# A change to a kernel

A Trainium2 kernel in raw Bass. Each change is traced through the code before it is run; then its result is given, and at the end why.

## The inputs

From the reference program:

~~~python
D_MODEL = 1024
BATCH = 1
SEQ = 2048
DEPTH = 1
NORM_EPS = 1e-6
D_MIX = 2 * D_MODEL
GLA_HEADS = 4
GLA_DK = D_MODEL // (2 * GLA_HEADS)
GLA_DV = D_MODEL // GLA_HEADS
GLA_KEY = GLA_HEADS * GLA_DK
GLA_VAL = GLA_HEADS * GLA_DV
GLA_GATE_RANK = 16
GLA_TAU = 16.0
GLA_CHUNK = 64
SSD_INNER = D_MIX - GLA_VAL
SSD_HEAD_DIM = 64
SSD_HEADS = SSD_INNER // SSD_HEAD_DIM
SSD_GROUPS = 2
SSD_STATE = 128
SSD_CONV = 4
SSD_CHUNK = 128
SSD_CONV_DIM = SSD_INNER + 2 * SSD_GROUPS * SSD_STATE
PROJ_SIZES = (GLA_KEY, GLA_KEY, GLA_VAL, GLA_VAL, GLA_GATE_RANK,
              SSD_INNER, SSD_CONV_DIM, SSD_HEADS)
D_PROJ = sum(PROJ_SIZES)
PROJ_SPLITS = tuple(sum(PROJ_SIZES[:i + 1]) for i in range(len(PROJ_SIZES) - 1))
kernel_name = "hybrid_gla_ssd_parallel_heads"
_drawn_inputs = setup_inputs
def setup_inputs(seed: int = 0) -> dict:
    key = jax.random.key(seed)
    ks = jax.random.split(key, 20)
    f32 = jnp.float32
    nrm = lambda k, shape, s: jax.random.normal(k, shape, f32) * s
    dt0 = jnp.exp(jax.random.uniform(ks[10], (DEPTH, SSD_HEADS), f32,
                                     np.log(1e-3).astype(np.float32), np.log(1e-1).astype(np.float32)))
    return {
        "x": nrm(ks[0], (BATCH, SEQ, D_MODEL), 1.0),
        "c": nrm(ks[1], (BATCH, D_MODEL), 1.0),
        "ada_w": nrm(ks[2], (DEPTH, D_MODEL, 3 * D_MODEL), D_MODEL ** -0.5),
        "ada_b": nrm(ks[3], (DEPTH, 3 * D_MODEL), 0.01),
        "pre_norm_w": 1.0 + nrm(ks[4], (DEPTH, D_MODEL), 0.1),
        "w_in": nrm(ks[5], (DEPTH, D_MODEL, D_PROJ), D_MODEL ** -0.5),
        "gla_gate_w2": nrm(ks[6], (DEPTH, GLA_GATE_RANK, GLA_KEY), GLA_GATE_RANK ** -0.5),
        "gla_gate_b": nrm(ks[7], (DEPTH, GLA_KEY), 0.1),
        "gla_norm_w": 1.0 + nrm(ks[8], (DEPTH, GLA_DV), 0.1),
        "conv_w": nrm(ks[9], (DEPTH, SSD_CONV, SSD_CONV_DIM), SSD_CONV ** -0.5),
        "conv_b": nrm(ks[11], (DEPTH, SSD_CONV_DIM), 0.01),
        "dt_bias": dt0 + jnp.log(-jnp.expm1(-dt0)),
        "a_log": jnp.log(jax.random.uniform(ks[12], (DEPTH, SSD_HEADS), f32, 1.0, 16.0)),
        "d_skip": 1.0 + nrm(ks[13], (DEPTH, SSD_HEADS), 0.1),
        "ssd_norm_w": 1.0 + nrm(ks[14], (DEPTH, SSD_INNER), 0.1),
        "w_out": nrm(ks[15], (DEPTH, D_MIX, D_MODEL), D_MIX ** -0.5),
        "post_norm_w": 1.0 + nrm(ks[16], (DEPTH, D_MODEL), 0.1),
    }
def setup_inputs(seed=0):
    import zlib
    import numpy as np
    out = dict(_drawn_inputs(seed))
    spreads = {}
    factors = {'ada_b': 4.112, 'conv_b': 8.0, 'd_skip': 20.717}
    for name, (base, spread) in spreads.items():
        noise = np.random.default_rng([zlib.crc32(name.encode()), seed]).standard_normal(out[name].shape)
        drawn = base * np.exp(spread * noise) if base else spread * noise
        out[name] = __import__('jax').numpy.asarray(drawn.astype(out[name].dtype))
    for name, factor in factors.items():
        out[name] = (out[name] * factor).astype(out[name].dtype)
    return out
~~~

## The kernel

This version passes the check below. Parts that the changes do not touch are left out, as marked.

~~~python
from contextlib import ExitStack
import concourse.bass as bass
from concourse import mybir
F32 = mybir.dt.float32
F32R = mybir.dt.float32r
BF16 = mybir.dt.bfloat16
I32 = mybir.dt.int32
ALU = mybir.AluOpType
ACT = mybir.ActivationFunctionType
P = 128
HI, LO = 0, 1
PASSES = ((HI, HI), (HI, LO), (LO, HI))
# ... lines 13 to 16 left out
def build(nc, x, c, ada_w, ada_b, pre_norm_w, w_in, gla_gate_w2, gla_gate_b, gla_norm_w, conv_w, conv_b,
          dt_bias, a_log, d_skip, ssd_norm_w, w_out, post_norm_w, out):
    _, T, D = x.shape
    KT = D // P
    RANK, KEY = gla_gate_w2.shape[1:]
    DK = P
    GH = KEY // DK
    DV = gla_norm_w.shape[1]
    VAL = GH * DV
    SH = dt_bias.shape[1]
    SP_ = ssd_norm_w.shape[1] // SH
    INNER = SH * SP_
    TAPS, CONV = conv_w.shape[1:]
    NS = P
    G = (CONV - INNER) // (2 * NS)
    HG = SH // G
# ... lines 33 to 36 left out
    assert DK ** -0.5 * (2 * DK) ** 0.5 > 1 and DV == 2 * P and D == 1024 and SH == RANK == 16
    CQ, CK, CV = 0, KEY, 2 * KEY
    CG = CV + VAL
    CR = CG + VAL
    CZ = CR + RANK
    CX = CZ + INNER
    CD = CX + CONV
# ... lines 44 to 49 left out
    w_rows = w_in[0].rearrange("(k p) n -> p k n", p=P)
    h_d = nc.dram_tensor("h", (NB, P, KT, B1), F32, kind="Internal").ap()
    dt_d = nc.dram_tensor("step_sizes", (SH, T), F32, kind="Internal").ap()
    ac_d = nc.dram_tensor("step_sums", (NB2, SH, B2), F32, kind="Internal").ap()
# ... lines 54 to 60 left out
    with ExitStack() as whole:
        ps = whole.enter_context(nc.psum_tensor("ps", [P, 8, 512], F32))
        ident = whole.enter_context(nc.sbuf_tensor("ident", [P, P], F32))
        with nc.sbuf_tensor("late_w", [P, 6, KT * 2 * P], F32) as late_w:
# ... lines 65 to 67 left out
        with nc.sbuf_tensor("ada", [P, 2, KT, D], F32) as ada:
# ... lines 69 to 74 left out
        with ExitStack() as parts:
            tok = parts.enter_context(nc.sbuf_tensor("tok", [P, T // P, 4, SH], F32))
            conv_col = parts.enter_context(nc.sbuf_tensor("conv_col", [P, TAPS, CONV // P], F32))
            convb_col = parts.enter_context(nc.sbuf_tensor("convb_col", [P, CONV // P], F32))
            d_row = parts.enter_context(nc.sbuf_tensor("d_row", [P, SH], F32))
            ssd_norm_col = parts.enter_context(nc.sbuf_tensor("ssd_norm_col", [P, G * XT], F32))
            attention = front(nc, whole, x, c, ada_w, ada_b, pre_norm_w, post_norm_w, w_rows, dt_bias, a_log, gla_gate_w2, gla_gate_b,
                  gla_norm_w, conv_w, conv_b, d_skip, ssd_norm_w, ps, ident, tok, conv_col, convb_col, d_row,
                  ssd_norm_col, w, w_raw, ada, hl, h_d, dt_d, ac_d, gate_d, y_d, ssd_column, T, D, KT, GH, DK, DV, RANK,
                  SH, TAPS, CQ, CK, CV, CG, CR, CD, CH, B1, NB, TB, B2, w_out, w_sum_d)
# ... lines 85 to 88 left out
            recurrence = ssd(nc, whole, attention[5], y_stored, unit_done, h_ready, xd_ready, w_rows, w_sum_d, conv_col, convb_col, d_row,
# ... lines 90 to 128 left out
def front(nc, sems, x, c, ada_w, ada_b, pre_norm_w, post_norm_w, w_rows, dt_bias, a_log, gla_gate_w2, gla_gate_b, gla_norm_w,
          conv_w, conv_b, d_skip, ssd_norm_w, ps, ident, tok, conv_col, convb_col, d_row, ssd_norm_col, w, w_raw, ada, hl, h_d,
          dt_d, ac_d, gate_d, y_d, ssd_column, T, D, KT, GH, DK, DV, RANK, SH, TAPS, CQ, CK, CV, CG, CR, CD, CH, B1, NB,
# ... lines 132 to 135 left out
    R0 = 32
    RC = R0 + SH
    L0 = 64
# ... lines 139 to 144 left out
    HK = KT // 2
# ... lines 146 to 154 left out
    with ExitStack() as ctx:
        def sb(name, shape, dt=F32):
            return ctx.enter_context(nc.sbuf_tensor(name, shape, dt))
        def sem(name):
            return sems.enter_context(nc.semaphore(name))
# ... lines 160 to 163 left out
        w2 = sb("w2", [P, GH * DK], F32R)
        gb = sb("gb", [P, GH])
        x_sb = sb("x_sb", [P, TB, D])
        with ExitStack() as head:
            x_full = head.enter_context(nc.sbuf_tensor("x_full", [P, 2, B1], F32))
            wg = head.enter_context(nc.sbuf_tensor("wg", [P, KT, P], F32R))
            code_lo = head.enter_context(nc.sbuf_tensor("code_lo", [RC, B1], F32))
            code_raw = head.enter_context(nc.sbuf_tensor("code_raw", [RC, B1], F32))
        late = sb("late", [P, 3, D])
        dtb = sb("dtb", [RC, 1])
# ... lines 174 to 186 left out
        with ExitStack() as early:
            first_full = early.enter_context(nc.sbuf_tensor("first_full", [P, KT, B1], F32))
            ada_sum = early.enter_context(nc.sbuf_tensor("ada_sum", [P, 2, D], F32))
            wg_raw = early.enter_context(nc.sbuf_tensor("wg_raw", [P, KT, RC], F32))
# ... lines 191 to 213 left out
        w2_raw = code_raw[0:RANK]
# ... lines 215 to 229 left out
        consts_ready = sem("f_consts"); loads = sem("f_loads"); c_loaded = sem("f_c_loaded")
        cols_loaded = sem("f_cols_loaded"); late_cols_loaded = sem("f_late_cols_loaded");
        ada_loaded = [sem(f"f_ada_loaded{i}") for i in range(KT)]
# ... lines 233 to 237 left out
        even_ready = sem("f_even_ready"); odd_ready = sem("f_odd_ready"); h_hi = sem("f_h_hi"); h_low = sem("f_h_low")
        first_stored = sem("f_first_stored"); h_stored = [sem(f"f_h_stored{i}") for i in range(2)]
        again_hi = sem("f_again_hi"); again_low = sem("f_again_low")
        gate_w_hi = sem("f_gate_w_hi"); gate_w_ready = sem("f_gate_w_ready")
# ... lines 242 to 264 left out
        def full(m, k):
            return first_full[:, k, :] if m == 0 else x_full[:, k % 2, :]
        def full_ready(eng, m, k):
            wait(eng, odd_ready if k % 2 else even_ready, m * (KT // 2) + k // 2 + 1)
        def sync(sp, part):
            def load_ada(j, r):
                src = ada_w[0, r * P:(r + 1) * P, 0:2 * D].rearrange("p (s n) -> p s n", s=2)
                sp.dma_start(ada[:, j, r, :].rearrange("p (s n) -> p s n", s=2), src[:, :, j * HK * P:(j + 1) * HK * P]
                             ).then_inc(ada_loaded[j * HK + r // 2], 16)
# ... lines 274 to 278 left out
            def load_w(h, u):
                wait(sp, w_ready, h * U + u - 1)
                src = column(h, u) if h < GH else ssd_column(0, u)
                sp.dma_start(w_raw[:, u % 2], w_rows[:, :, src:src + P]).then_inc(raw_loaded[u % 2], 16)
# ... lines 283 to 285 left out
            def store_dt(b):
                sp.wait_ge(code_raw_ready, b + 1)
                sp.dma_start(dt_d[:, b * B1:(b + 1) * B1], code_raw[R0:RC, :]).then_inc(dt_stored, 16)
# ... lines 289 to 310 left out
            def main():
                sp.dma_start(c_col[:, :], c.rearrange("a (k p) -> p (a k)", p=P), allow_slow_non_contiguous=True).then_inc(c_loaded, 16)
# ... lines 313 to 326 left out
                for n in range(STEPS):
# ... lines 328 to 335 left out
                    if n == SIZES_AT:
                        sp.wait_ge(dt_stored, 16 * NB)
                        for j in range(T // B2):
                            sp.dma_start(dt_x[j * SH:(j + 1) * SH, :], dt_d[:, j * B2:(j + 1) * B2]
# ... lines 340 to 375 left out
            sp.wait_ge(y_stored, 48 * STEPS)
            for i in range(2):
                sp.wait_ge(h_stored[i], (NB - 1) * (KT // 2) * 16)
            sp.wait_ge(dt_stored, 16 * NB)
        def gpsimd(pool):
            pool.dma_start(ada_col[:, :], ada_b[0, 0:2 * D].rearrange("(k p) -> p k", p=P), allow_slow_non_contiguous=True).then_inc(cols_loaded, 16)
            pool.dma_start(pre_col[:, :], pre_norm_w[0].rearrange("(k p) -> p k", p=P), allow_slow_non_contiguous=True).then_inc(cols_loaded, 16)
            pool.memset(ident[:, :], 0.0).then_inc(consts_ready, 1)
            pool.memset(causal[:, :], 1.0).then_inc(consts_ready, 1)
            pool.memset(ones[:, :], 1.0).then_inc(consts_ready, 1)
            pool.memset(neg_half[:, :], -0.5).then_inc(consts_ready, 1)
            pool.memset(wg_raw[:, :, RANK:R0], 0.0).then_inc(consts_ready, 1)
            pool.memset(dtb[:, :], 0.0).then_inc(consts_ready, 1)
            pool.wait_ge(consts_ready, 6)
            pool.affine_select(out=ident[:, :], in_=ident[:, :], compare_op=ALU.not_equal, fill=1.0,
# ... lines 391 to 404 stand in the diff
                pool.dma_start(gb[:, :], gla_gate_b[0].rearrange("(h p) -> p h", p=P), allow_slow_non_contiguous=True).then_inc(loads, 16)
                pool.dma_start(norm_col[:, :], gla_norm_w[0].rearrange("(k p) -> p k", p=P), allow_slow_non_contiguous=True).then_inc(loads, 16)
            def load_late_cols():
                for t in range(TAPS):
                    pool.dma_start(conv_col[:, t, :], conv_w[0, t].rearrange("(k p) -> p k", p=P), allow_slow_non_contiguous=True).then_inc(late_cols_loaded, 16)
                pool.dma_start(convb_col[:, :], conv_b[0].rearrange("(k p) -> p k", p=P), allow_slow_non_contiguous=True).then_inc(late_cols_loaded, 16)
                pool.dma_start(d_row[:, :], d_skip[0].partition_broadcast(P)).then_inc(late_cols_loaded, 16)
                pool.dma_start(ssd_norm_col[:, :], ssd_norm_w[0].rearrange("(k p) -> p k", p=P), allow_slow_non_contiguous=True).then_inc(late_cols_loaded, 16)
                for j in range(T // B2):
                    pool.dma_start(a_col[j * SH:(j + 1) * SH, :], a_log.rearrange("a h -> h a"), allow_slow_non_contiguous=True).then_inc(a_loaded, 16)
            def x_rstds(b):
                pool.wait_ge(xms_ready, b * TB + TB)
                wait(pool, xn_ready, b * TB)
                pool.tensor_scalar(x_mse[:, :], x_ms[:, :], EPS, None, ALU.add).then_inc(xmse_ready, 1)
                pool.wait_ge(xmse_ready, b + 1)
                pool.tensor_tensor(x_rstd[:, :], x_mse[:, :], neg_half[:, :], ALU.pow).then_inc(xrstd_ready, 1)
            def rstd_of(m):
                pool.wait_ge(ms_ready, m + 1)
                pool.tensor_scalar(mse[:, :], ms[:, :], EPS, None, ALU.add).then_inc(mse_ready, 1)
                pool.wait_ge(mse_ready, m + 1)
                wait(pool, on_ready, m)
                pool.tensor_tensor(rstd[:, :], mse[:, :], neg_half[:, 0:1], ALU.pow).then_inc(rstd_ready, 1)
            def out_sum(f, i):
                if i == 0:
                    pool.wait_ge(rows_loaded, 32 + 16 * f + 16)
                to, a, b, op = ((4, 1, 3, ALU.subtract), (5, 0, 1, ALU.add), (1, 0, 3, ALU.add), (3, 2, 3, ALU.add),
                                (2, 2, 0, ALU.subtract))[i]
                if i == 2:
                    pool.wait_ge(out_summed, 5 * f + 2)
                if i > 2:
# ... lines 435 to 440 stand in the diff
                    rstd_of((n - 1) * TB)
                if n == SUMS_AT:
                    for i in range(5):
                        out_sum(0, i)
                if n + 1 < NB:
                    x_rstds(n + 1)
                if n == 0:
                    load_late_cols()
                if n == GATE_AT:
                    pool.wait_ge(dt_step, 12)
                    pool.memset(gate_sum, 0.0).then_inc(gate_step, 1)
                if n > 0:
                    for t in range(1, TB):
                        rstd_of((n - 1) * TB + t)
# ... lines 455 to 468 left out
        def scalar(act):
# ... lines 470 to 478 left out
            def free_full(eng, m, k):
                wait(eng, h_low, m * KT + k - 1)
                wait(eng, h_stored[k % 2], ((m - 1) * (KT // 2) + k // 2) * 16)
            def first_copy(k):
                act.wait_ge(turned, k + 1)
                act.activation(first_full[:, k, :], ps[:, FIRST_TURNS[k % 4], :], ACT.Copy).then_inc(first_raw, 1)
            def even_full(m, k, raw):
                if m > 0:
                    act.wait_ge(turned, m * KT + k + 1)
                    free_full(act, m, k)
                act.activation(full(m, k), raw, ACT.Identity, scale=gain[:, k:k + 1],
                               bias=mod[:, 0, k:k + 1]).then_inc(even_ready, 1)
            def high(m, k):
                full_ready(act, m, k)
                if k == 0:
# ... lines 494 to 499 stand in the diff
                act.activation(code_lo[:, :], ps[L0:L0 + RC, CODES, :], ACT.Copy).then_inc(code_lo_ready, 1)
            def code_high(m):
                act.wait_ge(code_raw_ready, m + 1)
                if m == 0:
                    act.wait_ge(consts_ready, 12)
                cols = slice(m * B1, (m + 1) * B1)
                act.activation(code[0:RANK, cols], code_raw[0:RANK, :], ACT.Copy).then_inc(code_hi, 1)
                act.activation(code[L0:L0 + RANK, cols], code_raw[0:RANK, :], ACT.Copy).then_inc(code_hi, 1)
            def w_high(h, u):
                act.wait_ge(raw_loaded[u % 2], (h * (U // 2) + u // 2 + 1) * 16)
                wait(act, unit_done, (h * NB - 1) * U + (u + 1 if u < UV else U))
                dst = part(u, HI) if h < GH else w[:, u, :, HI, :]
                act.activation(dst, w_raw[:, u % 2], ACT.Copy).then_inc(w_hi, 1)
            def gate_in(n):
                h = n // NB
                act.wait_ge(gates_done, n + 1)
                if n == 0:
                    act.wait_ge(loads, 96)
# ... lines 518 to 528 left out
            def evacuate(n, u):
# ... lines 530 to 539 left out
                act.activation(dst, ps[:, PROJ + u % 2, :], ACT.Copy).then_inc(unit_out, 1)
# ... lines 541 to 553 left out
            def again_high(n, q):
# ... lines 555 to 558 left out
                if n < STEPS:
                    act.activation(hl[:, n % 2, ks, HI, :], raw, ACT.Copy).then_inc(again_hi, 1)
                else:
                    act.activation(hl_ssd[:, 0, ks, HI, :], raw[:, :, 0:B2], ACT.Copy)
                    act.activation(hl_ssd[:, 1, ks, HI, :], raw[:, :, B2:B1], ACT.Copy).then_inc(again_hi, 1)
            def kt_copy(r, t):
# ... lines 565 to 567 left out
                act.activation(k_tok[:, :], k_turned, ACT.Copy).then_inc(kt_ready, 1)
            def normed(r, t, between=None):
# ... lines 570 to 579 left out
                act.activation(o_n[:, :], ps[:, O, 0:DV], ACT.Copy, scale=rstd[:, :]).then_inc(on_ready, 1)
# ... lines 581 to 649 left out
                    if i in W_SLOTS and s == NB - 1:
                        w_high(h + 1, W_SLOTS.index(i))
                    if m < NB:
                        if i in (1, 2) and m > 1:
                            for t in ((1, 2), (3,))[i - 1]:
                                x_square(m, t)
                        if i >= 5:
                            high(m, i - 5)
                        if i >= 4 and i % 2 == 0:
                            even_full(m, i - 4, ps[:, X_TURNS[i % 2], :])
                    if m >= NB and i in H_SLOTS:
                        again_high(m, H_SLOTS.index(i))
            act.wait_ge(c_loaded, 16)
            act.activation(c_act[:, :], c_col[:, :], ACT.Silu).then_inc(c_ready, 1)
# ... lines 664 to 675 stand in the diff
            for k in range(KT):
                first_copy(k)
            w_high(0, 0)
            w_high(0, 1)
            for k in range(0, KT, 2):
                act.wait_ge(gain_ready, k // HK + 1)
                if k == 0:
# ... lines 683 to 689 stand in the diff
            code_part(0)
            evacuate(0, 0)
            evacuate(0, 1)
            code_high(0)
            act.wait_ge(xrstd_ready, 2)
            for t in range(2, TB):
                act.activation(x_sb[:, t, :], x_sb[:, t, :], ACT.Copy, scale=x_rstd[:, t:t + 1]).then_inc(xn_ready, 1)
            w_high(0, 3)
            for n in range(STEPS):
                step(n)
            m = (STEPS - 1) * TB
            act.wait_ge(small_stored, 32 + KT * 16)
            act.wait_ge(kt_done, m + 1)
            act.activation(k_all, ps[:, LEFT, :], ACT.Copy).then_inc(kt_ready, 1)
# ... lines 704 to 712 left out
            for t in range(0, TB, 2):
                act.activation(o_all[:, t, :], ps[:, LAST_O[t], 0:DV], ACT.Copy,
                               scale=x_rstd[:, t:t + 1]).then_inc(on_ready, 1)
        def vector(dve):
# ... lines 717 to 719 left out
                    dve.tensor_scalar(x_sb[:, t, :], x_sb[:, t, :], x_rstd[:, t:t + 1], None,
                                      ALU.mult).then_inc(xn_ready, 1)
            def odd_full(m, k, raw):
                if m > 0:
                    dve.wait_ge(turned, m * KT + k + 1)
                    wait(dve, h_low, m * KT + k - 1)
                    wait(dve, h_stored[k % 2], ((m - 1) * (KT // 2) + k // 2) * 16)
                dve.tensor_scalar(full(m, k), raw, gain[:, k:k + 1], mod[:, 0, k:k + 1],
                                  ALU.mult, ALU.add).then_inc(odd_ready, 1)
            def low(m, k):
                dve.wait_ge(h_hi, m * KT + k + 1)
                dve.tensor_tensor(hl[:, m % 2, k, LO, :], full(m, k), hl[:, m % 2, k, HI, :].bitcast(F32),
                                  ALU.subtract).then_inc(h_low, 1)
            def code_sum(m):
                dve.wait_ge(code_lo_ready, m + 1)
                if m == 0:
                    dve.wait_ge(loads, 64)
                wait(dve, code_ready, m)
                wait(dve, dt_stored, m * 16)
                dve.scalar_tensor_tensor(out=code_raw[:, :], in0=ps[0:RC, CODES, :], scalar=dtb[:, :],
                                         in1=code_lo[:, :], op0=ALU.add, op1=ALU.add).then_inc(code_raw_ready, 1)
            def code_low(m):
                dve.wait_ge(code_hi, 2 * m + 2)
                cols = slice(m * B1, (m + 1) * B1)
                dve.tensor_tensor(code[R0:R0 + RANK, cols], code_raw[0:RANK, :], code[0:RANK, cols].bitcast(F32),
                                  ALU.subtract).then_inc(code_ready, 1)
            def again_lows(n, q):
                dve.wait_ge(again_hi, (n - NB) * (KT // 2) + q + 1)
                ks = slice(2 * q, 2 * q + 2)
                raw = x_sb[:, q, :].rearrange("p (k n) -> p k n", k=2)
                if n < STEPS:
                    last = dve.tensor_tensor(hl[:, n % 2, ks, LO, :], raw, hl[:, n % 2, ks, HI, :].bitcast(F32),
                                             ALU.subtract)
                else:
                    for b in range(2):
                        last = dve.tensor_tensor(hl_ssd[:, b, ks, LO, :], raw[:, :, b * B2:(b + 1) * B2],
                                                 hl_ssd[:, b, ks, HI, :].bitcast(F32), ALU.subtract)
                last.then_inc(again_low, 1)
            def w_low(h, u):
                dve.wait_ge(w_hi, h * U + u + 1)
                hi, lo = (part(u, HI), part(u, LO)) if h < GH else (w[:, u, :, HI, :], w[:, u, :, LO, :])
                dve.tensor_tensor(lo, w_raw[:, u % 2], hi.bitcast(F32), ALU.subtract).then_inc(w_ready, 1)
            def gate_sums(n):
                dve.wait_ge(soft_step, n * 3 + 3)
                dve.scalar_tensor_tensor(out=xg[:, :], in0=xg[:, :], scalar=0.0, in1=soft[:, :],
                                         op0=ALU.min, op1=ALU.subtract).then_inc(loga_ready, 1)
# ... lines 766 to 771 left out
            def differences(n):
# ... lines 773 to 775 left out
                dve.tensor_tensor(e_mid[:, :].rearrange("p (t n) -> p t n", n=P),
                                  cb[:, :, CH - 1:CH].broadcast_to([P, TB, P]), cb, ALU.subtract)
                dve.tensor_tensor(e_end[:, :].rearrange("p (t n) -> p t n", n=P),
                                  cb[:, :, P - 1:P].broadcast_to([P, TB, P]), cb, ALU.subtract).then_inc(d_ready, 1)
# ... lines 780 to 807 left out
            def gated(r, t):
                m = r * TB + t
                dve.wait_ge(ot_done, m + 1)
                if r == 0 and t == 0:
                    dve.wait_ge(loads, 96)
# ... lines 813 to 822 left out
            def difference(done):
                dve.wait_ge(y_ready, done)
                dve.tensor_tensor(y_diff[:, :, :, :], y[:, 1::2], y[:, 0::2], ALU.subtract).then_inc(diff_ready, 1)
            def step(n):
                h, s = n // NB, n % NB
                m = n + 1
                for i in range(4 if n == 0 else 0, 3 * TB):
# ... lines 830 to 832 left out
                    if n < NB and i == 0:
                        low(n, KT - 1)
# ... lines 835 to 855 left out
                    if m < NB:
                        if i == 3 and m > 1:
                            x_normed(m)
                        if i >= 5:
                            low(m, i - 5)
                        if i >= 4 and i % 2 == 1:
                            odd_full(m, i - 4, ps[:, X_TURNS[i % 2], :])
# ... lines 863 to 873 left out
            def size_sums():
# ... lines 875 to 886 left out
                dve.tensor_tensor(dt_last.rearrange("p (t n) -> p t n", n=P),
                                  tiles[:, :, P - 1:P].broadcast_to([P, B2 // P, P]), tiles,
                                  ALU.subtract).then_inc(dt_step, 1)
            def sizes_out():
                dve.wait_ge(dt_step, 10)
                by_tile = tok[:, :, :, :].rearrange("p (j c) q h -> p c j q h", c=B2 // P)
                for j in range(B2 // P):
                    for q in range(4):
                        last = dve.tensor_copy(by_tile[:, j, :, q, :], ps[:, LEFT + j, q * P:(q + 1) * P]
                                               .rearrange("p (j h) -> p j h", h=SH))
# ... lines 897 to 909 left out
            def add_ada(j, r):
                dve.wait_ge(ada_loaded[j * HK + r // 2], 32)
# ... lines 912 to 914 left out
                else:
                    dve.wait_ge(sum_ready, j * (KT - OWN[0]) + r - OWN[j])
                    dve.scalar_tensor_tensor(out=ada_sum[:, j, :], in0=ada[:, j, r, :], scalar=c_act[:, r:r + 1],
                                             in1=ada_sum[:, j, :], op0=ALU.mult, op1=ALU.add).then_inc(sum_ready, 1)
            def gains(j):
                ks = slice(j * HK, (j + 1) * HK)
                dve.wait_ge(mod_done, j + 1)
                dve.tensor_copy(mod[:, :, ks], ps[:, MODS[j], 0:KT].rearrange("p (s k) -> p s k", s=2)).then_inc(mod_ready, 1)
                dve.wait_ge(mod_ready, j + 1)
                dve.scalar_tensor_tensor(out=gain[:, ks], in0=mod[:, 1, ks], scalar=1.0, in1=pre_col[:, ks],
                                         op0=ALU.add, op1=ALU.mult).then_inc(gain_ready, 1)
                dve.wait_ge(gain_ready, j + 1)
            def first_pair(k):
                odd_full(0, k + 1, first_full[:, k + 1, :])
# ... lines 929 to 940 stand in the diff
            gains(0)
            dve.wait_ge(first_raw, KT)
            odd_full(0, 1, first_full[:, 1, :])
            w_low(0, 0)
            low(0, 0)
            w_low(0, 1)
            low(0, 1)
            first_pair(2)
# ... lines 949 to 956 stand in the diff
            code_low(0)
            w_low(0, 3)
            for n in range(STEPS):
                step(n)
            m = (STEPS - 1) * TB
            dve.wait_ge(att_cleared, 1)
            dve.wait_ge(att_done, m + 1)
            for t in range(TB):
                cols = slice(t * P, (t + 1) * P)
                dve.copy_predicated(att_all[:, cols], causal[:, :].bitcast(I32), ps[:, LEFT + 1, cols]
                                    ).then_inc(att_ready, 1)
            for t in range(TB - 1):
                dve.wait_ge(kv_done, m + 1 + t // 2)
                dve.wait_ge(state_ready, m + t)
# ... lines 971 to 989 left out
            difference(m + 2)
        def tensor(pe, part):
            def mods_row(j, r):
                pe.wait_ge(ada_loaded[j * HK + r // 2], 32)
                for f in range(KT):
                    pe.matmul(ps[:, MODS[j], f:f + 1], ada[:, j, r, f * P:(f + 1) * P], c_act[:, r:r + 1], start=False,
                              stop=False)
            def mods_start(j):
                bias = ada_col[:, :].rearrange("p (s k) -> p s k", s=2)[:, :, j * HK:(j + 1) * HK]
                pe.matmul(ps[:, MODS[j], 0:KT].rearrange("p (s k) -> p s k", s=2), ident[:, :], bias, start=True, stop=False)
            def mods(j):
                pe.wait_ge(sum_ready, (j + 1) * KT - sum(OWN[:j + 1]))
                for f in range(KT):
                    mm = pe.matmul(ps[:, MODS[j], f:f + 1], ada_sum[:, j, f * P:(f + 1) * P], ones[:, 0:1], start=False,
# ... lines 1004 to 1013 stand in the diff
                    if k == KT - 1:
                        mm.then_inc(unit_done, 1)
            def turn_x(m, k, bank):
                for t in range(TB):
                    mm = pe.transpose(ps[:, bank, t * P:(t + 1) * P], x_sb[:, t, k * P:(k + 1) * P], ident[:, :])
# ... lines 1019 to 1025 stand in the diff
                    mm = pe.matmul(ps[:, CODES, :], wg[:, k, :], hl[:, m % 2, k, p, :], start=(k == 0 and p == HI),
                                   stop=(k == KT - 1 and p == LO))
                if k == KT - 1:
                    mm.then_inc(codes_done, 1)
            def half_unit(n, u, half):
                h, par = n // NB, n % 2
                if half == 0:
                    pe.wait_ge(w_ready, h * U + (u + 1 if u < UV else U))
                    wait(pe, unit_out, n * U + u - 1)
                if u < UV:
                    for k in range(half * KT // 2, (half + 1) * KT // 2):
                        if u == 0 and 0 < n < NB:
                            pe.wait_ge(h_low, n * KT + k + 1)
                        if u == 0 and n >= NB:
                            pe.wait_ge(again_low, (n - NB) * (KT // 2) + k // 2 + 1)
# ... lines 1041 to 1075 left out
                mm = pe.matmul(ps[:, O, 0:DV], att[:, :], v[:, t, :], start=True, stop=fresh)
                if not fresh:
                    pe.wait_ge(state_ready, m)
                    mm = pe.matmul(ps[:, O, 0:DV], q_all[:, t * P:(t + 1) * P], state[:, :], start=False, stop=True)
                mm.then_inc(o_done, 1)
                wait(pe, state_ready, m)
                wait(pe, y_ready, m)
                pe.matmul(ps[:, KV, 0:DV], k_tok[:, :], v[:, t, :], start=True, stop=True).then_inc(kv_done, 1)
            def turn(r, t):
                m = r * TB + t
                pe.wait_ge(on_ready, m + 1)
                pe.wait_ge(state_ready, m + 1)
                wait(pe, y_ready, m)
                for f in range(2):
                    mm = pe.transpose(o_turned[:, f * P:(f + 1) * P], o_n[:, f * P:(f + 1) * P], ident[:, :])
# ... lines 1091 to 1096 stand in the diff
                pe.matmul(ps[:, STEP, :], w2[:, h * DK:(h + 1) * DK], code[:, s * B1:(s + 1) * B1], start=True,
                          stop=True).then_inc(gates_done, 1)
            def turn_sizes():
                pe.wait_ge(dt_step, 9)
                for j in range(B2 // P):
                    for q in range(4):
                        mm = pe.transpose(ps[:, LEFT + j, q * P:(q + 1) * P], dts[:, q, j * P:(j + 1) * P], ident[:, :])
                mm.then_inc(dt_step, 1)
            def sum_gate():
                pe.wait_ge(gate_added, KT)
                for j in range(2):
                    mm = pe.matmul(ps[0:1, LEFT + j, :], ones[:, 0:1], gate_sum[:, j * 512:(j + 1) * 512], start=True,
                                   stop=True)
                mm.then_inc(gate_step, 1)
            def step(n):
                m = n + 1
                for i in range(4 if n == 0 else 0, 3 * TB):
# ... lines 1114 to 1124 left out
                    if m < NB:
# ... lines 1126 to 1131 left out
                        if i >= 7:
                            codes(m, i - 7)
                    if 0 < n < NB and i == 0:
                        for k in range(KT - 3, KT):
                            codes(n, k)
# ... lines 1137 to 1140 left out
            def main():
                pe.wait_ge(consts_ready, 8)
# ... lines 1143 to 1145 left out
                for r in range(OWN[0]):
                    mods_row(0, r)
                pe.wait_ge(xn_ready, TB)
                for k in range(KT):
                    wait(pe, first_raw, k - 3)
                    turn_x(0, k, FIRST_TURNS[k % 4])
                mods(0)
                pe.wait_ge(first_raw, KT)
                mods_start(1)
                for k in range(HK):
                    if k == HK - 1:
                        mods(1)
                    first_units(k)
                    if 0 < k <= OWN[1]:
# ... lines 1160 to 1165 stand in the diff
                m = (STEPS - 1) * TB
                pe.wait_ge(prod_ready, STEPS)
                pe.wait_ge(gate_step, 3)
                for t in range(TB):
                    cols = slice(t * P, (t + 1) * P)
                    mm = pe.transpose(ps[:, LEFT, cols], k_end[:, cols], ident[:, :])
                mm.then_inc(kt_done, 1)
                for t in range(TB):
                    cols = slice(t * P, (t + 1) * P)
                    mm = pe.matmul(ps[:, LEFT + 1, cols], k_mid[:, cols], q_mid[:, cols], start=True, stop=True)
                mm.then_inc(att_done, 1)
                pe.wait_ge(unit_out, STEPS * U)
                pe.wait_ge(kt_ready, m + 1)
                for t in range(TB - 1):
# ... lines 1180 to 1214 left out
def ssd(nc, sems, handed, y_stored, unit_done, h_ready, xd_ready, w_rows, w_sum_d, conv_col, convb_col, d_row, norm_col, ps, ident, tok, w, w_raw, hl_all, halves, w_even,
# ... lines 1216 to 1219 left out
    S = T // B2
# ... lines 1221 to 1227 left out
    with ExitStack() as ctx:
        def sb(name, shape, dt=F32):
            return ctx.enter_context(nc.sbuf_tensor(name, shape, dt))
        def sem(name):
            return sems.enter_context(nc.semaphore(name))
# ... lines 1233 to 1236 left out
        before = sb("c_before", [P, UCONV, HIST + B2])
# ... lines 1238 to 1263 left out
        ac_loaded = sem("c_ac_loaded"); consts_ready = sem("c_consts")
# ... lines 1265 to 1287 left out
        def sync(sp, part):
            def load_w(g, u):
                wait(sp, w_ready, order(g, u) - 1)
                if g < G:
                    sp.dma_start(w_raw[:, u % 2], w_rows[:, :, column(g, u):column(g, u) + P]).then_inc(raw_loaded[u % 2], 16)
# ... lines 1293 to 1356 left out
        def gpsimd(pool):
            pool.wait_ge(handed["att_done"], handed["last_scores"])
            pool.wait_ge(handed["again_low"], handed["h_parts"])
            pool.memset(past[:, :], 0.0).then_inc(consts_ready, 1)
            pool.memset(before[:, :, 0:HIST], 0.0).then_inc(consts_ready, 1)
            pool.wait_ge(consts_ready, 2)
            pool.affine_select(out=past[:, :], in_=past[:, :], compare_op=ALU.is_ge, fill=-1e30,
                               base=0, pattern=[[1, P]], channel_multiplier=-1).then_inc(consts_ready, 1)
            pool.wait_ge(handed["y_stored"], handed["all_y"])
            pool.memset(neg_half[:, :], -0.5).then_inc(consts_ready, 1)
            pool.wait_ge(consts_ready, 4)
# ... lines 1368 to 1393 left out
            def step(r, g, b):
# ... lines 1395 to 1402 left out
                pool.tensor_tensor(y_diff[:, :, :], y[:, 0], y[:, 1], ALU.subtract).then_inc(diff_ready, 1)
# ... lines 1404 to 1407 left out
        def scalar(act):
# ... lines 1409 to 1412 left out
            def w_high(g, u):
                act.wait_ge(raw_loaded[u % 2], raw_count(g, u))
                if g < G:
                    wait(act, unit_done, (g * S - 1) * UP + used(u))
                    act.activation(part(u, HI), w_raw[:, u % 2], ACT.Copy).then_inc(w_hi, 1)
                else:
                    act.wait_ge(unit_done, (g * S - 1) * UP + u // 2 + 1)
                    act.activation(w_even[:, u, HI, :], w_raw[:, u % 2, 0:KT // 2].rearrange("p k n -> p (k n)"),
                                   ACT.Copy).then_inc(w_hi, 1)
            def h_high(n, q, par):
                act.wait_ge(h_loaded[q], (n - 1) * 16)
                wait(act, unit_done, (n - 1) * UP)
                if isinstance(n, int) and n >= G * S:
                    act.activation(halves[:, (n - G * S) * 2 + q // 2, (q % 2) * FQ:(q % 2 + 1) * FQ, HI, :],
                                   h_raw[:, q].rearrange("p k n -> p (k n)").rearrange("p (f n) -> p f n", n=P),
                                   ACT.Copy).then_inc(h_hi, 1)
                else:
                    act.activation(hl[:, par, q * QK:(q + 1) * QK, HI, :], h_raw[:, q], ACT.Copy).then_inc(h_hi, 1)
            def evacuate(n, g, u, par):
                act.wait_ge(unit_done, n * UP + u + 1)
                if u < UCONV:
                    wait(act, hist_ready, n)
                    ch = channel(g, u)
                    act.activation(before[:, u, HIST:], ps[:, PROJ + u % 2, 0:B2], ACT.Copy)
# ... lines 1437 to 1459 left out
            def normed(r, t):
# ... lines 1461 to 1463 left out
                act.activation(yn[:, :], yt[:, t, :], ACT.Copy, scale=rstd[:, t:t + 1]).then_inc(yn_ready, 1)
            def weighted(r, g, t):
# ... lines 1466 to 1469 left out
                for f in range(XT):
                    k = g * XT + f
                    last = act.activation(y[:, t, f, :], ps[:, YT, f * P:(f + 1) * P], ACT.Copy,
# ... lines 1473 to 1510 left out
            act.wait_ge(consts_ready, 3)
# ... lines 1512 to 1522 left out
        def vector(dve):
            def w_low(g, u):
                dve.wait_ge(w_hi, order(g, u) + 1)
                if g < G:
                    dve.tensor_tensor(part(u, LO), w_raw[:, u % 2], part(u, HI).bitcast(F32),
                                      ALU.subtract).then_inc(w_ready, 1)
                else:
                    dve.tensor_tensor(w_even[:, u, LO, :], w_raw[:, u % 2, 0:KT // 2].rearrange("p k n -> p (k n)"),
                                      w_even[:, u, HI, :].bitcast(F32), ALU.subtract).then_inc(w_ready, 1)
            def h_low(n, q, par):
                dve.wait_ge(h_hi, (n - 2) * QS + q + 1)
                ks = slice(q * QK, (q + 1) * QK)
                if isinstance(n, int) and n >= G * S:
                    half = halves[:, (n - G * S) * 2 + q // 2, (q % 2) * FQ:(q % 2 + 1) * FQ]
                    dve.tensor_tensor(half[:, :, LO, :],
                                      h_raw[:, q].rearrange("p k n -> p (k n)").rearrange("p (f n) -> p f n", n=P),
                                      half[:, :, HI, :].bitcast(F32), ALU.subtract).then_inc(h_ready, 1)
                    return
                dve.tensor_tensor(hl[:, par, ks, LO, :], h_raw[:, q], hl[:, par, ks, HI, :].bitcast(F32),
                                  ALU.subtract).then_inc(h_ready, 1)
# ... lines 1543 to 1601 left out
            def segments(n, g, b):
                dve.wait_ge(ac_loaded, n * 16 + 16)
                wait(dve, y_done, n * TB2)
                for t in range(TB2):
                    for h in range(HG):
                        k = g * HG + h
                        own = tok[:, bass.ds(b * TB2 + t, 1), 1, k:k + 1].rearrange("p a h -> p (a h)")
                        last = dve.scalar_tensor_tensor(
                            out=decay[:, h, t * P:(t + 1) * P], in0=ac[:, h, t * P:(t + 1) * P], scalar=own,
                            in1=past[:, :], op0=ALU.subtract, op1=ALU.min)
                last.then_inc(seg_ready, 1)
            def step(n, g, b, par, rg, rb, first_of_group, last_of_group):
# ... lines 1614 to 1618 left out
                for u in range(UP):
# ... lines 1620 to 1644 left out
                    if back and u in H_SLOTS:
                        h_low(n + 1, H_SLOTS.index(u), 1 - par)
            dve.wait_ge(consts_ready, 3)
# ... lines 1648 to 1768 left out
def project_out(nc, sems, y_stored, unit_done, h_ready, xd_ready, units, quarters_h, stores, tiles, x, w_out, out, ps, gate_d, y_d, w_sum_d, w_raw, spare, halves, w_even, w_odd, D, KT, NB2, TB2):
# ... lines 1770 to 1778 left out
    w_rows = w_out[0].rearrange("(s k p) n -> k p s n", s=2, p=P)
# ... lines 1780 to 1795 left out
    with ExitStack() as ctx:
        def sb(name, shape, dt=F32):
            return ctx.enter_context(nc.sbuf_tensor(name, shape, dt))
        def sem(name):
            return sems.enter_context(nc.semaphore(name))
# ... lines 1801 to 1815 left out
        consts_ready = sem("d_consts"); gate_loaded = sem("d_gate_loaded")
# ... lines 1817 to 1824 left out
        def sync(sp):
# ... lines 1826 to 1835 left out
            def load_w(v):
                i, f = v // KT + 1, v % KT
                wait(sp, w_ready, v - 1)
                if W_SUMS[i] is None:
                    (half, col, _), = PRODUCTS[i][1]
                    src = w_rows[f, :, half, col * HN:(col + 1) * HN]
# ... lines 1842 to 1874 left out
        def gpsimd(pool):
            pool.wait_ge(y_stored, stores)
            pool.wait_ge(h_ready, quarters_h)
            pool.memset(neg_half[:, :], -0.5).then_inc(consts_ready, 1)
            pool.memset(ms[:, :], 0.0).then_inc(consts_ready, 1)
            pool.wait_ge(consts_ready, 2)
            def combine(first, second, signs):
                if signs == (1, 1):
                    return pool.tensor_tensor(first, first, second, ALU.add)
                if signs == (1, -1):
                    return pool.tensor_tensor(first, first, second, ALU.subtract)
                return pool.tensor_tensor(first, second, first, ALU.subtract)
# ... lines 1887 to 1904 left out
        def scalar(act):
            def a_high(j):
# ... lines 1907 to 1911 left out
                act.activation(halves[:, j % 4, :, HI, :], a_term(j, 0).rearrange("p (f n) -> p f n", n=P), ACT.Copy
                               ).then_inc(a_hi, 1)
            def w_high(v):
# ... lines 1915 to 1917 left out
                act.activation(weight(i)[:, f, HI, :], w_part(v), ACT.Copy).then_inc(w_hi, 1)
            def copy(j):
                p = j % NB2
                for (r, c), how in PRODUCTS[j // NB2][2]:
                    if how == 0:
                        wait(act, prod_done, j + 1 - IN_TAIL)
                        act.activation(mixed[:, p, r, c, :], ps[:, j % 8, :], ACT.Copy).then_inc(copied, 1)
# ... lines 1925 to 1931 left out
            act.wait_ge(consts_ready, 2)
# ... lines 1933 to 1946 left out
        def vector(dve):
            def a_low(j):
                dve.wait_ge(a_hi, j + 1 - HALVES_IN_TAIL)
                half = halves[:, j % 4]
                dve.tensor_tensor(half[:, :, LO, :], a_term(j, 0).rearrange("p (f n) -> p f n", n=P),
                                  half[:, :, HI, :].bitcast(F32), ALU.subtract).then_inc(a_ready, 1)
            def w_low(v):
                i, f = v // KT + 1, v % KT
                dve.wait_ge(w_hi, v + 1)
                dve.tensor_tensor(weight(i)[:, f, LO, :], w_part(v), weight(i)[:, f, HI, :].bitcast(F32),
                                  ALU.subtract).then_inc(w_ready, 1)
            def add(j):
# ... lines 1959 to 1966 left out
                for r, c, how in terms:
                    old = mixed[:, p, 0, 1, :] if i == TWICE else mixed[:, p, r, c, :]
                    last = dve.tensor_tensor(mixed[:, p, r, c, :], old, bank, ALU.add if how > 0 else ALU.subtract)
# ... lines 1970 to 2013 left out
_INS = ["x", "c", "ada_w", "ada_b", "pre_norm_w", "w_in", "gla_gate_w2", "gla_gate_b", "gla_norm_w", "conv_w", "conv_b",
        "dt_bias", "a_log", "d_skip", "ssd_norm_w", "w_out", "post_norm_w"]
# ... lines 2016 to 2029 left out
~~~

## The check

Each version is built for the chip and then run in the instruction-level simulator with its race detector on. The run must end, and the outputs must be finite and agree with the reference within bounds. A version can fail by a data race, a semaphore race, a deadlock, NaN or inf, wrong values, a read of memory that it has not written, or a refusal by the build. The simulator fills memory that was never written with NaN and refuses most reads of bytes that still belong to an earlier tile.

## Change 1, to the kernel above

~~~diff
--- before.py
+++ after.py
@@ -391,14 +391,16 @@
                                base=0, pattern=[[-1, P]], channel_multiplier=1).then_inc(consts_ready, 1)
             pool.affine_select(out=causal[:, :], in_=causal[:, :], compare_op=ALU.is_ge, fill=0.0,
                                base=0, pattern=[[1, P]], channel_multiplier=-1).then_inc(consts_ready, 1)
-            pool.dma_start(wg_raw[:, :, 0:RANK], w_rows[:, :, CR:CR + RANK]).then_inc(loads, 16)
-            pool.dma_start(wg_raw[:, :, R0:RC], w_rows[:, :, CD:CD + SH]).then_inc(loads, 16)
-            pool.dma_start(dtb[R0:RC, :], dt_bias.rearrange("a h -> h a"), allow_slow_non_contiguous=True).then_inc(loads, 16)
-            pool.dma_start(w2_raw[:, :], gla_gate_w2[0]).then_inc(loads, 16)
             pool.memset(wg[:, :, :].bitcast(F32), 0.0).then_inc(consts_ready, 1)
             pool.memset(w2[:, :].bitcast(F32), 0.0).then_inc(consts_ready, 1)
             pool.memset(code[:, :].bitcast(F32), 0.0).then_inc(consts_ready, 1)
             pool.memset(att[:, :], 0.0).then_inc(consts_ready, 1)
+            def load_code_weights():
+                pool.wait_ge(ada_loaded[HK + HK - 2], 32)
+                pool.dma_start(wg_raw[:, :, 0:RANK], w_rows[:, :, CR:CR + RANK]).then_inc(loads, 16)
+                pool.dma_start(wg_raw[:, :, R0:RC], w_rows[:, :, CD:CD + SH]).then_inc(loads, 16)
+                pool.dma_start(dtb[R0:RC, :], dt_bias.rearrange("a h -> h a"), allow_slow_non_contiguous=True).then_inc(loads, 16)
+                pool.dma_start(w2_raw[:, :], gla_gate_w2[0]).then_inc(loads, 16)
             def load_gate_cols():
                 pool.wait_ge(mod_done, 2)
                 pool.wait_ge(loads, 64)
@@ -435,6 +437,7 @@
                     pool.wait_ge(out_summed, 5 * f + i)
                 pool.tensor_tensor(quarters[:, to, :], quarters[:, a, :], quarters[:, b, :], op).then_inc(out_summed, 1)
             x_rstds(0)
+            load_code_weights()
             load_gate_cols()
             for n in range(STEPS):
                 if n > 0:
@@ -494,6 +497,14 @@
                     wait(act, unit_done, (m - 1) * U)
                     wait(act, codes_done, m - 1)
                 act.activation(hl[:, m % 2, k, HI, :], full(m, k), ACT.Copy).then_inc(h_hi, 1)
+            def code_weights_high():
+                act.wait_ge(loads, 64)
+                act.wait_ge(consts_ready, 9)
+                act.activation(wg[:, :, 0:RC], wg_raw[:, :, :], ACT.Copy).then_inc(gate_w_hi, 1)
+            def gate_weights_high():
+                act.wait_ge(consts_ready, 10)
+                act.activation(w2[0:RANK, :], w2_raw[:, :], ACT.Copy).then_inc(gate_w_hi, 1)
+                act.activation(w2[R0:R0 + RANK, :], w2_raw[:, :], ACT.Copy).then_inc(gate_w_hi, 1)
             def code_part(m):
                 act.wait_ge(codes_done, m + 1)
                 wait(act, code_raw_ready, m)
@@ -664,12 +675,6 @@
             act.preload_act_table_set("natural_log_exp_and_others")
             for t in range(TB):
                 x_square(0, t)
-            act.wait_ge(loads, 64)
-            act.wait_ge(consts_ready, 9)
-            act.activation(wg[:, :, 0:RC], wg_raw[:, :, :], ACT.Copy).then_inc(gate_w_hi, 1)
-            act.wait_ge(consts_ready, 10)
-            act.activation(w2[0:RANK, :], w2_raw[:, :], ACT.Copy).then_inc(gate_w_hi, 1)
-            act.activation(w2[R0:R0 + RANK, :], w2_raw[:, :], ACT.Copy).then_inc(gate_w_hi, 1)
             act.wait_ge(xrstd_ready, 1)
             for t in range(TB):
                 act.activation(x_sb[:, t, :], x_sb[:, t, :], ACT.Copy, scale=x_rstd[:, t:t + 1]).then_inc(xn_ready, 1)
@@ -683,7 +688,10 @@
                     act.wait_ge(first_raw, KT)
                 even_full(0, k, first_full[:, k, :])
                 high(0, k)
+                if k == HK:
+                    code_weights_high()
                 high(0, k + 1)
+            gate_weights_high()
             w_high(0, 2)
             for t in range(TB):
                 x_square(1, t)
@@ -929,12 +937,6 @@
                 low(0, k)
                 low(0, k + 1)
             dve.wait_ge(c_ready, 1)
-            dve.wait_ge(gate_w_hi, 1)
-            dve.tensor_tensor(wg[:, :, L0:L0 + RC], wg_raw[:, :, :], wg[:, :, 0:RC].bitcast(F32),
-                              ALU.subtract).then_inc(gate_w_ready, 1)
-            dve.wait_ge(gate_w_hi, 3)
-            dve.tensor_tensor(w2[L0:L0 + RANK, :], w2_raw[:, :], w2[0:RANK, :].bitcast(F32),
-                              ALU.subtract).then_inc(gate_w_ready, 1)
             for r in range(OWN[0], KT):
                 add_ada(0, r)
             dve.wait_ge(cols_loaded, 32)
@@ -949,8 +951,16 @@
             for r in range(OWN[1], KT):
                 add_ada(1, r)
             gains(1)
-            first_pair(4)
+            odd_full(0, HK + 1, first_full[:, HK + 1, :])
+            low(0, HK)
+            dve.wait_ge(gate_w_hi, 1)
+            dve.tensor_tensor(wg[:, :, L0:L0 + RC], wg_raw[:, :, :], wg[:, :, 0:RC].bitcast(F32),
+                              ALU.subtract).then_inc(gate_w_ready, 1)
+            low(0, HK + 1)
             first_pair(6)
+            dve.wait_ge(gate_w_hi, 3)
+            dve.tensor_tensor(w2[L0:L0 + RANK, :], w2_raw[:, :], w2[0:RANK, :].bitcast(F32),
+                              ALU.subtract).then_inc(gate_w_ready, 1)
             w_low(0, 2)
             code_sum(0)
             x_normed(1, range(2))
@@ -1004,10 +1014,13 @@
                                    stop=(f == KT - 1))
                 mm.then_inc(mod_done, 1)
             def first_units(k):
-                codes(0, k)
+                if k == KT - 1:
+                    codes(0, k - 1)
+                    codes(0, k)
                 for u in range(2):
                     if k == 0:
                         pe.wait_ge(w_ready, u + 1)
+                    pe.wait_ge(h_low, k + 1)
                     for i, (a, b) in enumerate(PASSES):
                         mm = pe.matmul(ps[:, PROJ + u, :], w[:, u, k, a, :], hl[:, 0, k, b, :],
                                        start=(k == 0 and i == 0), stop=(k == KT - 1 and i == 2))
@@ -1019,7 +1032,7 @@
                 mm.then_inc(turned, 1)
             def codes(m, k):
                 if k == 0:
-                    pe.wait_ge(gate_w_ready, 2)
+                    pe.wait_ge(gate_w_ready, 1)
                     wait(pe, code_raw_ready, m)
                 pe.wait_ge(h_low, m * KT + k + 1)
                 for p in (HI, LO):
@@ -1091,6 +1104,8 @@
                 mm.then_inc(ot_done, 1)
             def gates(n):
                 h, s = n // NB, n % NB
+                if n == 0:
+                    pe.wait_ge(gate_w_ready, 2)
                 if n < NB:
                     pe.wait_ge(code_ready, n + 1)
                 wait(pe, att_ready, (n - 1) * TB + 1)
@@ -1160,6 +1175,9 @@
                         mods_row(1, k - 1)
                 for k in range(HK, KT):
                     first_units(k)
+                    if k < KT - 1:
+                        codes(0, 2 * (k - HK))
+                        codes(0, 2 * (k - HK) + 1)
                 for n in range(STEPS):
                     step(n)
             def last_outputs():
~~~

### Trace

1. Hunks in order.
 - Pool preamble: four DMAs (two into `wg_raw`, one into `dtb`, one into `w2_raw`, each adding 16 to `loads`) move into `load_code_weights`, behind `pool.wait_ge(ada_loaded[HK + HK - 2], 32)`.
 - Pool main: that function is called after `x_rstds(0)`, before `load_gate_cols()`.
 - ACT: two new functions hold the high copies into `wg` and `w2`, with the `loads` and `consts_ready` waits; the old block before `xrstd_ready` goes.
 - ACT loop: `code_weights_high()` sits between `high(0, 4)` and `high(0, 5)`, and `gate_weights_high()` after the loop.
 - DVE: both low parts leave the start. The `wg` one lands between `low(0, 4)` and `low(0, 5)`, the `w2` one after `first_pair(6)`.
 - PE: `first_units` runs codes only at k = 7 and gains an `h_low` wait. `codes` waits for `gate_w_ready` 1, `gates(0)` for 2, and the second half calls codes in pairs.

2. Pool wait. `D == 1024` gives KT = 8 and HK = 4, so the index is 6. `load_ada(j, r)` increments `ada_loaded[j * HK + r // 2]`, so index 6 is j = 1 with r = 4 and 5: two DMAs, full value 32. DVE and PE wait for the same 32 in `add_ada` and `mods_row`. The next Pool function already waits for `mod_done` 2, which needs all of `ada`, so the new wait is weaker than one that follows it. The order of SP's own waits before the loads is left out. The printed `load_ada` body has none.

3. `loads` as a counter. The first four DMAs bring it to 64. `load_gate_cols` keeps `pool.wait_ge(loads, 64)` before its own DMAs, so only the four intended DMAs can fill the 64 that ACT and DVE wait for. With each at its full 16, the sum has no substitute increments.

4. Initial contents. `wg_raw[:, :, RANK:R0]` and `dtb` are memset among the first six `consts_ready` increments, and `pool.wait_ge(consts_ready, 6)` still precedes the moved DMAs. Columns 0:16, 16:32 and 32:48 of `wg_raw` are therefore all written, and `dtb[32:48]` is loaded after its memset. `consts_ready` counts 6, then 8 after the selects, 9 for `wg`, 10 for `w2`, 11 for `code` and 12 for `att`. The moved ACT waits of 9 and 10 still name the right memsets.

5. ACT and DVE, run by hand for deadlock.
 - ACT at k = 4 waits for `gain_ready` 2, does `even_full(0, 4)`, then `high(0, 4)` (`h_hi` = 5), then waits for `loads` 64 and does the `wg` copy (`gate_w_hi` = 1). Then `high(0, 5)` needs `odd_ready` 3.
 - DVE does `gains(1)`, then `odd_full(0, 5)` (`odd_ready` = 3) with no dependence on the new copy, then `low(0, 4)` on `h_hi` 5, then waits for `gate_w_hi` 1, then `gate_w_ready` = 1, then `low(0, 5)` on `h_hi` 6.
 - The last pair: `first_pair(6)` gives `odd_ready` 4, so ACT can do `high(0, 7)`. The lows of 6 and 7 follow. ACT then does the two `w2` copies (`gate_w_hi` = 3), which DVE awaits, then `w_high(0, 2)`, which DVE's `w_low(0, 2)` awaits.
 - Does `loads` 64 depend on any of this? Pool reaches the DMAs after `x_rstds(0)`, which needs only x squares, and `ada_loaded[6]`. No cycle.

6. PE order. For k = 0, `first_units` waits for `w_ready` 1, `h_low` 1, then `w_ready` 2; DVE issues `w_low(0, 0)`, `low(0, 0)`, `w_low(0, 1)`. At k = 3, `mods(1)` runs before any code matmul, and DVE's `add_ada(1, r)` does not wait for codes. At k = 4 the units run on `h_low` 5, then codes 0 and 1, the first waiting for `gate_w_ready` 1, which comes after `low(0, 4)`. k = 5 gives codes 2 and 3, k = 6 gives 4 and 5, and k = 7 gives 6 and 7 inside `first_units`, ahead of the units. Each of the eight slices occurs once, ascending; `start` falls on slice 0 HI and `stop` plus `codes_done` on slice 7 LO.

7. Could an `hl` read lose its order now that `codes(0, k)` no longer precedes the unit matmuls? The added `pe.wait_ge(h_low, k + 1)` closes it: `low` waits for `h_hi`, so both HI and LO slices are ready.

8. PSUM. Codes write a whole bank, `ps[:, CODES, :]`. The Trainium skill's PSUM page says a first matmul clears the written bits over its bank and quadrants. The group now opens later. The old group was open over `mods(1)` and the PROJ groups, with a start after `mods_start(1)`, so CODES already had to be apart from those banks. Its reader `code_part(0)` waits for `codes_done` 1. Turns into x banks for block 1 come only in `step(0)`.

9. `w2_raw` is `code_raw[0:RANK]`: can the code values land on it too soon? `code_sum(0)` is the first writer of `code_raw`, on DVE, behind the low of `w2`, which itself waits for `gate_w_hi` 3. Both ACT reads and the DVE read are over first. The moved DMA writes it before `loads` 64, which the same engines wait for.

10. `gate_w_ready` at 1 instead of 2 for codes. Value 1 comes from the `wg` low, which waited for the ACT high, which waited for memset 9. Codes read only `wg` and `hl`. `w2` is first read in `gates`, where n = 0 waits for 2; later n follow on the same queue. `code_ready` still covers `code`, through `consts_ready` 12 in `code_high`.

11. `wg_raw` lives in `early`, whose space is reused by tiles in lines left out. Its last read is now the DVE low. ACT passes `high(0, 7)` only after `odd_ready` 4, from an instruction behind that read on DVE's in-order queue. The first evacuations also wait for `unit_done`, and `code_part(0)` waits for codes that need `gate_w_ready` 1. Every printed ACT writer after the loop is later than the read. An SP writer there cannot be checked from the printed lines.

12. Removed waits. ACT loses `loads` 64 and `consts_ready` 10 before normalising x. Those copies read `x_sb` and `x_rstd`, covered by `xrstd_ready`. DVE's `add_ada` reads `ada` and `c_act`, covered by `ada_loaded` and `c_ready`; `pre_col` by `cols_loaded`. PE keeps `consts_ready` 8 for `ident` and `ones`.

13. Operand forms are unchanged: the `w2` low has both inputs starting at partition 0, and the copies use the same start partitions 0 and 32.

14. Weighing. No fault is found in the printed lines. The riskiest new access is the late read of `w2_raw` under `code_raw`, closed by `dve.wait_ge(gate_w_hi, 3)` standing ahead of `code_sum(0)`. The remaining doubt is the unseen reuse of the `early` space and SP's hidden waits. The forecast is a pass.

Verdict before the run: it passes the check (chance of passing: 87 in 100).

### Result

The version failed with a data race.

~~~text
RaceCondition: Single-core race (core 0)
WRITE(code_raw) without proper synchronization with prior op READ(code_raw) which is DVE instruction #33, but this WRITE is only synchronized with DVE instructions through #32.
Prior Instruction I-5354 : DVE TensorTensor wait:S[f_gate_w_hi]>=3 out=[dt.float32r@w2_set+32768:[[512, 16], [1, 512]]] in=[dt.float32@code_raw_set:[[512, 16], [1, 512]], dt.float32@w2_set:[[512, 16], [1, 512]]] op=AluOpType.subtract  update:S[f_gate_w_ready]++1
Current Instruction I-5359 : DVE TensorScalarPtr wait:S[f_loads]>=64 out=[dt.float32@code_raw_set:[[512, 48], [1, 512]]] in=[dt.float32@ps_set+3072:[[4096, 48], [1, 512]], dt.float32@dtb_set:[[1, 48], [1, 1]], dt.float32@code_lo_set:[[512, 48], [1, 512]]] op0=AluOpType.add reverse0=False op1=AluOpType.add reverse1=False apply_transpose=False is_tensor_scalar_addr=False is_scalar_tensor_tensor=True is_tensor_tensor_scan=False negate_second_output=False  update:S[f_code_raw_ready]++1
~~~

## Trying a fix

The WRITE, I-5359, is `code_sum(0)` writing `code_raw`. The READ, DVE #33 (I-5354), is the `w2` low: its input is `w2_raw`, which is `code_raw[0:RANK]`. Step 9 takes queue order and `gate_w_hi` 3 as enough, but that wait covers ACT's reads, not DVE's own read, and the write is ordered only through #32. Before the change, `codes` waited for `gate_w_ready` 2, so `codes_done`, `code_part` and `code_lo_ready` carried the low's completion to `code_sum(0)`. Lowering that wait to 1 cut the chain. The repair can make the write await increment 2. A wait in `code_sum(0)` does so and leaves `codes` free of `w2`. The `wg` low keeps its chain, through `gate_w_ready` 1.

~~~diff
--- before.py
+++ after.py
@@ -743,4 +743,5 @@
                 if m == 0:
                     dve.wait_ge(loads, 64)
+                    dve.wait_ge(gate_w_ready, 2)
                 wait(dve, code_ready, m)
                 wait(dve, dt_stored, m * 16)
~~~

The `w2` low raises `gate_w_ready` to 2 when it completes, so the new wait orders the write of `code_raw` after that read. It cannot deadlock: both lows stand earlier on DVE's queue and need nothing from `code_sum`. No count changes, no third increment of `gate_w_ready` is printed, and no space is added. The remaining risk is a second fault behind this one, most likely in the reuse of `early` space by left-out lines. A pass is likely. Chance of passing: 88 in 100.

The patched version passed the check.

The run confirms the cause and shows no second fault; the patched version was not run on a chip. The patch cures the fault: `code_sum(0)` now waits for the completion of its queue-mate's read. Every hunk of the change stays, and `codes` still waits for 1.

## Why change 1 failed

The rule, from the message, is that queue order on DVE is not enough for a write over bytes that an earlier DVE instruction reads; a semaphore path, or an explicit drain, must carry that read's completion to the write.

Before the change one path ran through PE and ACT, because `codes` waited for both lows; DVE's own `sum_ready` and `gain_ready` waits, which then stood behind the lows, gave another, and the change moved the `w2` low behind those waits. Of the printed waits in `code_sum(0)` itself, `wait(dve, code_ready, m)` and `wait(dve, dt_stored, m * 16)` ask for 0 at m = 0. What is left through PE is the `h_low` wait for 8, raised by `low(0, 7)`, which stands immediately before the `w2` low and so is likely the last DVE instruction covered. The new wait in `gates` stands on PE behind the code matmuls that raise `codes_done`, so it does not order this write.

A chip would probably not be harmed (not run): the Trainium skill's PSUM page gives VectorE a strict FIFO queue, and `w_low(0, 2)` stands between the read and the write. The same-engine hazard measured on the skill's VectorE page is read after write, not this one.

The trace in hindsight. Step 9 asked the right question and closed it wrongly, with "the DVE read are over first". The `gate_w_hi` wait proves the two ACT reads complete, but only lets the DVE read start. Queue order was taken for completion.

Step 10 examined the lowering from 2 to 1 only for what `codes` and `gates` read. Following `codes_done` and `code_lo_ready` on to `code_sum(0)` would have shown that the old 2 also guarded the overwrite.

Step 11 is a different case and holds for the `wg_raw` read against the printed ACT writers: `odd_ready` 4 is the completion increment of a DVE instruction behind that read, and the message counts a wait on a DVE instruction as covering those through it. Step 14 named the exact access as riskiest, yet repeated the insufficient closing line.

To carry over. When a change lowers a semaphore wait, follow every later wait that depended on it, including one back on the producer's own engine. For an aliased buffer such as `w2_raw` in `code_raw`, find, before the overwrite, a wait, direct or carried through other engines, on the increment of each engine's last compute reader or of a later compute instruction or drain on that engine; for a compute reader on the overwriting engine itself an explicit drain serves too.
